# A change to a kernel

A Trainium2 kernel in raw Bass. Each change is traced through the code before it is run; then its result is given, and at the end why.

## The inputs

From the reference program:

~~~python
D_MODEL = 1024
BATCH = 1
SEQ = 256
DEPTH = 1
CHUNK = 64
HEAD_DIM = 64
N_HEADS_A = 8
N_HEADS_B = 8
D_A = N_HEADS_A * HEAD_DIM
D_B = N_HEADS_B * HEAD_DIM
D_MIX = D_A + D_B
N_LEFT_CHUNKS = 8
BAND_CHUNKS = N_LEFT_CHUNKS + 1
REL_CLIP = 128
Q_BLOCK = 128
D_FF = 2816
CONV_WIDTH = 3
LN_EPS = 1e-5
DEEPNORM_ALPHA = (2.0 * DEPTH) ** 0.25
DEEPNORM_BETA = (8.0 * DEPTH) ** -0.25
PROJ_COLS = 3 * D_A + N_HEADS_A + 3 * D_B
SPLITS = (D_A, 2 * D_A, 3 * D_A, 3 * D_A + N_HEADS_A,
          3 * D_A + N_HEADS_A + D_B, 3 * D_A + N_HEADS_A + 2 * D_B)
DEPTH_2 = 2
RET_HEADS = 4
RET_DK = 256
RET_DV = 512
RET_CHUNK = 128
MLA_HEADS = 8
MLA_NOPE = 128
MLA_ROPE = 64
MLA_V = 128
MLA_Q_RANK = 256
MLA_KV_RANK = 256
ATTN_Q_BLOCK = 128
MOBA_HEADS = 16
MOBA_DH = D_MODEL // MOBA_HEADS
MOBA_BLOCK = 256
MOBA_TOPK = 3
MOBA_Q_CHUNK = 32
ROPE_THETA = 10000.0
RMS_EPS = 1e-6
NEG = -1e30
DN_ALPHA = (2.0 * DEPTH_2) ** 0.25
DN_BETA = (8.0 * DEPTH_2) ** -0.25
N_ODD = DEPTH_2 // 2
def setup_inputs(seed=0):
    out = dict(first_inputs(seed))
    for name, value in second_inputs(seed + 1).items():
        if name != "x":
            out[name + "_2"] = value
    return out
def setup_inputs(seed=0):
    import zlib
    import numpy as np
    out = dict(_drawn_inputs(seed))
    spreads = {}
    factors = {'rel_bias': 3.554,
     'conv_b': 6.068,
     'ln2_b': 2.72,
     'q_norm_even_2': 8.0,
     'w_uq_even_2': 2.99,
     'kv_norm_even_2': 8.0}
    for name, (base, spread) in spreads.items():
        noise = np.random.default_rng([zlib.crc32(name.encode()), seed]).standard_normal(out[name].shape)
        drawn = base * np.exp(spread * noise) if base else spread * noise
        out[name] = __import__('jax').numpy.asarray(drawn.astype(out[name].dtype))
    for name, factor in factors.items():
        out[name] = (out[name] * factor).astype(out[name].dtype)
    return out
~~~

## The kernel

This version passes the check below. Parts that the changes do not touch are left out, as marked.

~~~python
from contextlib import ExitStack
import numpy as np
import concourse.bass as bass
from concourse import mybir
ALU = mybir.AluOpType
ACT = mybir.ActivationFunctionType
AX_X = mybir.AxisListType.X
F32 = mybir.dt.float32
F32R = mybir.dt.float32r
I32 = mybir.dt.int32
P = 128
S = 256
NT = S // P
D = 1024
KT = D // P
# ... lines 16 to 20 left out
AHEAD = 4
LATE = dict(out1=6, down=6, out2=6, out3=4)
TURN_WAIT = 4
HELD = 11
NEG = -1e30
LN_EPS = 1e-5
RMS_EPS = 1e-6
ALPHA1 = 2.0 ** 0.25
ALPHA2 = 4.0 ** 0.25
HD = 64
SCALE_64 = HD ** -0.5
SCALE_MLA = 192 ** -0.5
MAGIC = 12582912.0
TWO_PI = 6.283185307179586
PI_HALF = 1.5707963267948966
PI_SAFE = 3.1415925
C1 = 6.28125
C2 = float(np.float32(0.0019350051879882812))
C3 = TWO_PI - C1 - C2
QA, KA, VA, FA, QB, KB, VB = 0, 512, 1024, 1536, 1544, 2056, 2568
RQ, RK, RV, RG, MQ, MKV, MKR, MG = 0, 1024, 2048, 4096, 6144, 6400, 6656, 6720
def bank_of(first, x):
    return first + x if first >= 4 else (first + x) % 4
def chunks():
    out = []
    def add(name, kind, n_units, src, tiles, who, evac, pick, **kw):
        out.append(dict(name=name, kind=kind, n=n_units, src=src, tiles=tiles, who=who, evac=evac, pick=pick, **kw))
    k8 = list(range(KT))
    def cols(c0, n):
        return list(range(c0, c0 + n))
    def feat(name, c0, s, half):
        add(f"{name}{half}", "F", 2, "X", k8, "act", ("copy_feat", name[0], s, 2 * half, 2),
            ("w_in", None, cols(c0 + 256 * half, 256)))
    add("f", "F", 1, "X", k8, "dve", ("forget",), ("w_in", None, cols(FA, 8)), m=8)
    feat("kA", KA, 0, 0)
    feat("qA", QA, 0, 0)
    add("vA", "A", 4, "X", k8, "act", ("copy_tok", 0), ("w_in", None, cols(VA, 512)))
    feat("kA", KA, 0, 1)
    feat("qA", QA, 0, 1)
    feat("kB", KB, 1, 0)
    feat("qB", QB, 1, 0)
    add("vB", "A", 4, "X", k8, "act", ("copy_tok", 1), ("w_in", None, cols(VB, 512)))
    for unit in (2, 3):
        for name, c0 in (("k", KB), ("q", QB)):
            add(f"{name}B1{unit - 2}", "F", 1, "X", k8, "act", ("copy_feat", name, 1, unit, 1),
                ("w_in", None, cols(c0 + P * unit, P)))
    add("out1", "B", 8, "S", k8, "dve", ("norm", 0), ("w_out", k8, None))
    add("up01", "A", 4, "X", k8, "act", ("up_tok",),
        ("w_up", None, cols(0, P) + cols(DFF, P) + cols(P, P) + cols(DFF + P, P)), by_token=True)
    for j in range(2, FT):
        add(f"up{j}", "W", 2, "X", k8, "dve", ("conv", j),
            ("w_up", None, cols(P * j, P) + cols(DFF + P * j, P)))
    add("down", "B", FT, "S", list(range(FT)), "dve", ("norm", 1), ("w_down", list(range(FT)), None), in_job=True)
    even_perm = list(range(0, 256, 2)) + list(range(1, 256, 2))
    turn_perm = [32 * e + 16 * g + i for g in (0, 1) for e in (0, 1) for i in range(16)]
    def mla(half):
        for a in (0, 1):
            add(f"mg{half}{a}", "F", 2, "X", k8, "dve", ("gate", 0, a),
                ("w_in_even", None, cols(MG + 512 * half + 256 * a, 256)), after_job=16 + 4 * half, at=2 + a)
        heads = range(4 * half, 4 * half + 4)
        add(f"mlaq{half}", "Q1", 2, "S", [20, 21], "dve", ("mla_q", half),
            ("w_uq_even", [0, 1], [c for h in heads for c in cols(192 * h, 128)]
             + [192 * h + 128 + i for h in heads for i in turn_perm]), after_job=16 + 4 * half)
        add(f"mlakv{half}", "Q2", 2, "S", [22, 23], "act", ("mla_kv", half),
            ("w_ukv_even", [0, 1], [c for h in heads for c in cols(256 * h, 128)]
             + [c for h in heads for c in cols(256 * h + 128, 128)]), after_job=16 + 4 * half)
    def ret_qk(r):
        for name, c0 in (("k", RK), ("q", RQ)):
            add(f"r{name}{r}", "F", 2, "X", k8, "dve", ("rope", name, 1 - r // 2, 2 * (r % 2), 256),
                ("w_in_even", None, [c0 + 256 * r + c for c in even_perm]), after_job=24 * (r // 2))
    def ret_v(r):
        add(f"rv{r}", "A", 4, "X", k8, "dve", ("ret_v", r), ("w_in_even", None, cols(RV + 512 * r, 512)), by_token=r == 0)
    def ret_g(r):
        s = 1 - r % 2
        add(f"rg{r}", "A", 4, "X", k8, "dve", ("gate", s), ("w_in_even", None, cols(RG + 512 * r, 512)),
            after_ret=max(r - 1, 0), after_job=24 if r == 1 else 0)
    ret_v(0)
    add("mqkv", "A", 4, "X", k8, "dve", ("rms",), ("w_in_even", None, cols(MQ, 256) + cols(MKV, 256)), by_token=True)
    add("kpe", "F", 1, "X", k8, "dve", ("rope", "kpe", 0, 0, 64), ("w_in_even", None, [MKR + i for i in turn_perm]), at=0, m=HD, beside=True)
    mla(0)
    ret_qk(0)
    ret_qk(1)
    mla(1)
    ret_g(0)
    ret_v(1)
    ret_g(1)
    ret_qk(2)
    ret_qk(3)
    for r in (2, 3):
        ret_v(r)
        ret_g(r)
    add("out2", "B", 24, "S", list(range(24)), "dve", ("norm", 2), ("w_out_even", list(range(16, 24)) + list(range(16)), None), at=2)
    def moba_v(half):
        add(f"mv{half}", "A", 4, "X", k8, "act", ("copy_tok", 1 - half), ("w_in_odd", None, cols(2048 + 512 * half, 512)),
            after_ret=4, by_token=half == 0)
    def moba_qk(half, a):
        for name, c0 in (("k", 1024), ("q", 0)):
            add(f"m{name}{half}{a}", "F", 2, "X", k8, "dve", ("rope", name, 1 - half, 2 * a, 64),
                ("w_in_odd", None, [c0 + 512 * half + 256 * a + 64 * h + i for h in range(4) for i in turn_perm]), after_ret=4)
    def moba_gate(half, a):
        add(f"mgt{half}{a}", "F", 2, "X", k8, "dve", ("gate", 1 - half, a),
            ("w_in_odd", None, cols(3072 + 512 * half + 256 * a, 256)), after_ret=4)
    moba_v(0)
    moba_qk(0, 0)
    moba_gate(0, 0)
    moba_qk(0, 1)
    moba_gate(0, 1)
    moba_qk(1, 0)
    moba_qk(1, 1)
    moba_v(1)
    moba_gate(1, 0)
    moba_gate(1, 1)
    add("out3", "B", 8, "S", k8, "dve", ("norm", 3), ("w_out_odd", k8, None), at=2)
    width = dict(F=1, W=2, A=2, B=4, Q1=4, Q2=4)
    at, held, n_act, n_dve, u = 0, [None] * 4, 0, 0, 0
    for c, ch in enumerate(out):
        w = width[ch["kind"]]
        if ch.get("in_job"):
            ch["bank"], ch["before"] = 4, {}
        else:
            at = ch.get("at", (at + w - 1) // w * w % 4)
            banks = [bank_of(at, x) for x in range(w)]
            ch["bank"], ch["before"] = at, {b: held[b] for b in banks if held[b] is not None}
            for b in banks:
                held[b] = c
            at = (at + w) % 4
        ch["u0"] = u
        u += ch["n"]
        if ch["who"] == "act":
            n_act += 1
        else:
            n_dve += 1
        ch["count"] = n_act if ch["who"] == "act" else n_dve
    return out
CH = chunks()
BY = {ch["name"]: i for i, ch in enumerate(CH)}
PIECES = [(c, i) for c, ch in enumerate(CH) for i in range(ch["n"])]
NU = len(PIECES)
OVER = {}
for _first, _tiles, _before in (([("up01", 0), ("up01", 1), ("up01", 2), ("up01", 3)], (8, 12, 16, 20), None),
                                ([("rv0", _i) for _i in range(4)], (0, 4, 8, 12), "down"),
                                ([("mv0", _i) for _i in range(4)], (0, 4, 8, 12), "out2")):
    for (_c, _i), _t in zip(_first, _tiles):
        OVER[CH[BY[_c]]["u0"] + _i] = (_t, None if _before is None else CH[BY[_before]]["u0"] + 16)
RINGED = [u for u in range(NU) if u not in OVER]
RING_AT = {u: i for i, u in enumerate(RINGED)}
def slot_free(u):
    if u in OVER:
        return OVER[u][1]
    return RINGED[RING_AT[u] - RING] + 1 if RING_AT[u] >= RING else None
def piece_size(u):
# ... lines 172 to 174 left out
    return 512 if (CH[c]["kind"], i) == ("Q1", 1) else PIECE
JOBS = []
for h in range(8):
    JOBS.append(dict(kind="fox", s=0, h=h, qk=["f", f"kA{h // 4}", f"qA{h // 4}"], v="vA", g=None, tile=h // 2))
for h in range(8):
    u = "0" if h < 4 else f"1{h // 2 - 2}"
    JOBS.append(dict(kind="band", s=1, h=h, qk=[f"kB{u}", f"qB{u}"], v="vB", g=None, tile=4 + h // 2))
for h in range(8):
    JOBS.append(dict(kind="mla", s=0, h=h % 4, qk=["kpe", f"mlaq{h // 4}", f"mlakv{h // 4}"], v=f"mlakv{h // 4}",
                     g=f"mg{h // 4}{h // 2 % 2}", tile=h))
for h in range(16):
    JOBS.append(dict(kind="moba", s=1 - h // 8, h=h % 8, qk=[f"mk{h // 8}{h // 4 % 2}", f"mq{h // 8}{h // 4 % 2}"], v=f"mv{h // 8}",
# ... lines 187 to 189 left out
TJ = []
def new_t(src, dst, split, bank, needs, tiles=1):
    TJ.append(dict(src=src, dst=dst, split=split, bank=bank, needs=needs, tiles=tiles))
    return len(TJ) - 1
def plan():
    order, given, pending, turning = [], set(), [], []
    state = dict(hi=0, lo=0, credit=0)
# ... lines 197 to 199 left out
    def background():
        if pending and pending[0][0] <= given:
            _, steps, gives = pending.pop(0)
# ... lines 203 to 205 left out
    def require(names):
        while not names <= given:
            if not pending[0][0] <= given:
                given.update(name for name, _ in turning)
# ... lines 210 to 220 left out
    def evacuate(c):
        emit(("evac", c))
        if CH[c]["evac"][0] in ("rope", "mla_q"):
# ... lines 224 to 226 left out
    def run(name, rate, needs=lambda i: set(), early=0, between=(), tail=(), inside={}, first=0):
        c = BY[name]
        ch = CH[c]
        n = ch["n"]
        late = LATE.get(name, 0)
        halves = [(i, part) for part in (0, 1) for i in range(early)]
        halves += [(i, part) for i in range(max(early, first), n - late) for part in (0, 1)]
        halves += [(i, 0) for i in range(n - late, n) if late] + [(i, 1, nn) for nn in (0, 1) for i in range(n - late, n) if late]
        split_to(ch["u0"] + early + first)
        for x, half in enumerate(halves):
            i, part = half[:2]
            u = ch["u0"] + i
            require(needs(i))
            for st in inside.get(half, ()):
                emit(st)
            if between and half in ((early - 1, 0), (0, 1)):
                emit(between[half[1]])
            emit(("mm", ch["u0"] + i) + half[1:])
            if late and i == n - 1 and part == 0:
                emit(("norm_first", ch["evac"][1]))
            if late and half == (n - 1, 1, 0):
# ... lines 248 to 271 left out
            if x == len(halves) - 1 - (2 if late else 0):
                for st in tail:
                    emit(st)
            if x == len(halves) - 1:
                evacuate(c)
    def attention(jobs):
# ... lines 278 to 283 left out
        def by_four(q, p):
            s0 = [("scores", q)] + ([] if p is None else [("pv", p)]) + [("soft", q)]
            units = [s0, [("exp", q), ("soft", q + 1)], [("exp", q + 1), ("soft", q + 2)], [("exp", q + 2), ("soft", q + 3)],
                     [("exp", q + 3), ("norm", q)], [("norm", q + 1)], [("norm", q + 2)], [("norm", q + 3)]] + [[] for _ in range(3)]
            at = 6 if of == "L1" else 7
            for i in range(4):
                units[at + i].append(("pt", q + i))
            if of == "L3":
                units.append([])
            need, gives = [set() for _ in units], [set() for _ in units]
            need[0] = {name for x in range(q, q + 4) for name in JOBS[x]["qk"]}
            if p is not None:
                need[0] |= {JOBS[p]["v"]}
                units[4].insert(1, ("yout", p))
                need[4] |= gates(p) | gates(p + 2)
                units[5].append(("ylo", p))
                gives[5] |= done(p) | done(p + 2)
            pending.extend(zip(need, units, gives))
# ... lines 302 to 308 left out
        if of == "L1":
            for q in (0, 4, 8):
                by_four(q, q - 4 if q else None)
            for e in (12, 14):
                s0, s1, s2, s3 = [("scores", e)], [("exp", e), ("soft", e + 1)], [("exp", e + 1), ("norm", e)], [("norm", e + 1)]
                need, gives = [set(JOBS[e]["qk"] + JOBS[e + 1]["qk"]), set(), set(), set()], [set() for _ in range(4)]
# ... lines 315 to 336 left out
        pending.append((set(), [("exp", e + 1), ("soft", o), ("norm", e)], set()))
        pending.append((set(), [("exp", o), ("soft", o + 1), ("norm", e + 1)], set()))
        pending.append((set(), [("pt", e), ("pt", e + 1), ("exp", o + 1), ("norm", o)], set()))
        pending.append(({JOBS[e]["v"]}, [("pv", e), ("norm", o + 1)], set()))
# ... lines 341 to 346 left out
    def retention(r):
# ... lines 348 to 352 left out
        pending.extend((set(), [], set()) for _ in range(3))
# ... lines 354 to 356 left out
    def turn_x(base, t):
        return [("turn", new_t(("x", t, q), ("X", t, q), True, 2 * t + q, base)) for q in range(2)]
# ... lines 359 to 385 left out
    for name in ("kA0", "qA0", "vA"):
        run(name, 0, first=name == "kA0", inside={(2, 1): [("bias",)]} if name == "vA" else {})
    attention(range(0, 16))
    for name in ("kA1", "qA1", "kB0", "qB0", "vB", "kB10", "qB10", "kB11", "qB11"):
        run(name, 1.25 if "B1" in name else 1.2)
# ... lines 391 to 394 left out
    first = [("turn", new_t(("up", t), ("conv", t), False, t, t, 2)) for t in (0, 1)]
    first = [first[0], ("conv", 0), first[1], ("conv", 1), ("gelu", 0)]
    for j in range(2, FT + 2):
        if j < FT:
            run(f"up{j}", 0, tail=first if j == 2 else (),
# ... lines 400 to 470 left out
BANKS = dict(pt=lambda n: [pt_bank(n)], pv=lambda n: [out_bank(n)], turn=lambda n: [TJ[n]["bank"]],
# ... lines 472 to 492 left out
for _s in ORDER:
    if _s[0] == "turn":
        d = TJ[_s[1]]["dst"]
# ... lines 496 to 498 left out
        elif d[0] == "X":
# ... lines 500 to 505 left out
            _seen[("S", JOBS[_j]["tile"])] = ("y", _last_of // 2)
    elif _s[0] == "mm":
        FILLED[_s] = dict(_seen)
# ... lines 509 to 537 left out
def build(nc, t):
    with ExitStack() as ctx:
        def sb(name, shape, dt=F32):
            return ctx.enter_context(nc.sbuf_tensor(name, shape, dt))
        def sem(name):
            return ctx.enter_context(nc.semaphore(name))
# ... lines 544 to 546 left out
        X = sb("X", [P, KT, 2, S], F32R)
# ... lines 548 to 553 left out
        qT = [sb(f"qT{s}", [P, 4, S]) for s in (0, 1)]
        kT = [sb(f"kT{s}", [P, 4, S]) for s in (0, 1)]
# ... lines 556 to 569 left out
        acc = ctx.enter_context(nc.psum_tensor("acc", [P, 8, 512], F32))
        job = acc[:, 4:8, :]
# ... lines 572 to 575 left out
        X_hi, X_lo = X[:, :, 0, :], X[:, :, 1, :]
# ... lines 577 to 584 left out
        ang = qT[0][:, 0:2, :]
        turns = qT[0][:, 2:4, :]
        wrap = qT[1][:, 0:2, :]
        sin_arg = kT[0][:, 0:2, :]
        cos_arg = kT[0][:, 2:4, :]
# ... lines 590 to 614 left out
        evac_act, evac_dve = sem("evac_act"), sem("evac_dve")
# ... lines 616 to 646 left out
        ROPES = [c for c, ch in enumerate(CH) if ch["evac"][0] in ("rope", "mla_q")]
        GATE = [c for c, ch in enumerate(CH) if ch["evac"][0] == "gate"]
        POW = []
        for s_ in ORDER:
            if s_[0] == "norm_first":
                POW.append(("norm", s_[1], 0))
            elif s_[0] == "evac" and CH[s_[1]]["evac"][0] == "norm":
                POW.append(("norm", CH[s_[1]]["evac"][1], 1))
# ... lines 655 to 658 left out
        def chunk_waits(eng, c, banks):
            waits = {}
            for b in banks:
                if b not in CH[c]["before"]:
                    continue
                old = CH[CH[c]["before"][b]]
                kind = old["evac"][0]
                if bank_of(0, b - old["bank"]) < 2 and kind == "norm":
                    waits[pow_in] = POW.index(("norm", old["evac"][1], 0)) + 1
                elif b < 2 and kind == "mla_q":
                    waits[qn_copied] = 1 + old["evac"][1]
                elif b < 2 and kind == "mla_kv":
                    waits[kn_copied] = 1 + old["evac"][1]
                elif b == old["bank"] and kind == "rms":
                    waits[raw_copied] = 1
                else:
                    who = evac_act if old["who"] == "act" else evac_dve
                    waits[who] = max(waits.get(who, 0), old["count"])
            for who, n in waits.items():
                eng.wait_ge(who, n)
        def wait_chunk_evac(eng, name):
            ch = CH[BY[name]]
            eng.wait_ge(evac_act if ch["who"] == "act" else evac_dve, ch["count"])
# ... lines 682 to 707 left out
        def bank_free(eng, step):
            for before in BANK_BEFORE[step]:
                kind, n = before[0], before[-1]
                if kind == "mm" and n == 0:
                    eng.wait_ge(pow_in, POW.index(("norm", 1, 0)) + 1)
# ... lines 713 to 736 left out
        def _(sp):
# ... lines 738 to 777 left out
        def _(pe):
            def three(out, a_hi, a_lo, b_hi, b_lo, start, stop):
                nc.tensor.matmul(out, a_hi, b_hi, start=start, stop=False)
                nc.tensor.matmul(out, a_hi, b_lo, start=False, stop=False)
                return nc.tensor.matmul(out, a_lo, b_hi, start=False, stop=stop)
            def wait_operand(step, ch, keys):
                seen = FILLED[step]
                if ch["name"] == "down":
                    pe.wait_ge(h_lo, max(k[1] for k in keys) + 1)
                else:
                    of = [seen[k] for k in keys]
                    turns, ys = [SPLIT_RANK[n] for kind, n in of if kind == "turn"], [n for kind, n in of if kind == "y"]
                    if turns:
                        pe.wait_ge(t_lo, max(turns) + 1)
                    if ys:
                        pe.wait_ge(y_lo, max(ys) + 1)
            def mm(step):
                u, part, whole = step[1], step[2], len(step) == 3
                c, i = PIECES[u]
                ch = CH[c]
                hi, lo = (X_hi, X_lo) if ch["src"] == "X" else (S_hi, S_lo)
                wh, wl = home(u, "hi"), home(u, "lo")
                kind, b0, tiles = ch["kind"], ch["bank"], ch["tiles"]
                if u == DOWN:
                    bank_free(pe, step)
                if kind in ("Q1", "Q2"):
                    if part == 0:
                        chunk_waits(pe, c, (2 * i, 2 * i + 1))
                elif i == 0 and kind == "B":
                    chunk_waits(pe, c, [bank_of(b0, 2 * part + x) for x in (0, 1)])
                elif i == 0 and ch.get("by_token"):
                    chunk_waits(pe, c, (b0 + part,))
                elif i == 0 and part == 0:
                    chunk_waits(pe, c, range(b0, b0 + (2 if kind in ("A", "W") else 1)))
                if u == 1 and part == 0:
                    pe.wait_ge(half_lo, 1)
                elif u == 1 or part == 0:
                    pe.wait_ge(lo_done, u + 1)
                last = None
                if ch.get("beside"):
                    wait_operand(step, ch, [("X", tt, part) for tt in range(NT)])
                    for k in range(4 * part, 4 * part + 4):
                        w = slice(k * P, (k + 1) * P)
                        nc.tensor.matmul(acc[:, b0, 0:S], wh[:, w], hi[:, k, :], start=k == 0, stop=False)
                        last = nc.tensor.matmul(acc[:, b0, 0:S], wh[:, w], lo[:, k, :], start=False, stop=k == KT - 1)
                elif kind == "F":
                    m = ch.get("m", P)
                    wait_operand(step, ch, [("X", tt, part) for tt in range(NT)])
                    for k in range(4 * part, 4 * part + 4):
                        w = slice(k * m, (k + 1) * m)
                        last = three(acc[0:m, b0, i * S:(i + 1) * S], wh[:, w], wl[:, w], hi[:, k, :], lo[:, k, :],
                                     k == 0, k == KT - 1)
                elif kind == "W":
                    wait_operand(step, ch, [("X", tt, part) for tt in range(NT)])
                    for k in range(4 * part, 4 * part + 4):
                        w = slice(k * P, (k + 1) * P)
                        nc.tensor.matmul(acc[:, b0 + i, :], wh[:, w], X[:, k, :, :], start=k == 0, stop=False)
                        last = nc.tensor.matmul(acc[:, b0 + i, 0:S], wl[:, w], X_hi[:, k, :], start=False, stop=k == KT - 1)
                elif ch.get("by_token"):
                    tt = part
                    wait_operand(step, ch, [("X", tt, 2 * i // 4)])
                    for e in range(2):
                        x = 2 * i + e
                        w = slice(e * 512, (e + 1) * 512)
                        last = three(acc[:, b0 + tt, :], hi[:, x, tt * P:(tt + 1) * P], lo[:, x, tt * P:(tt + 1) * P],
# ... lines 843 to 845 left out
                elif kind == "A":
                    x = 2 * i + part
                    k = tiles[x]
                    wait_operand(step, ch, [("X", tt, k // 4) for tt in range(NT)])
                    w = slice(part * 512, (part + 1) * 512)
                    for tt in range(NT):
                        last = three(acc[:, b0 + tt, :], hi[:, k, tt * P:(tt + 1) * P], lo[:, k, tt * P:(tt + 1) * P],
                                     wh[:, w], wl[:, w], x == 0, x == len(tiles) - 1)
                elif kind == "B":
                    k, tt = tiles[i], part
                    wait_operand(step, ch, [("X", tt, k // 4)] if ch["src"] == "X" else [("S", k)])
                    for nn in range(2) if whole else [step[3]]:
                        w = slice(nn * 512, (nn + 1) * 512)
                        last = three(acc[:, bank_of(b0, tt * 2 + nn), :], hi[:, k, tt * P:(tt + 1) * P],
# ... lines 860 to 864 left out
                elif i == 0:
                    wait_operand(step, ch, [("S", k) for k in tiles])
                    for f in (2 * part, 2 * part + 1):
                        for x, k in enumerate(tiles):
                            w = slice(x * 512 + f * P, x * 512 + f * P + P)
                            last = three(acc[:, b0 + f // 2, (f % 2) * S:(f % 2 + 1) * S], wh[:, w], wl[:, w],
                                         hi[:, k, :], lo[:, k, :], x == 0, x == 1)
                elif kind == "Q1":
                    for x, k in enumerate(tiles):
                        w = slice(x * 256 + part * P, x * 256 + part * P + P)
                        last = three(acc[:, b0 + 2, part * S:(part + 1) * S], wh[:, w], wl[:, w], hi[:, k, :], lo[:, k, :],
                                     x == 0, x == 1)
                else:
                    for x, k in enumerate(tiles):
                        w = slice(x * 512, x * 512 + 512)
                        last = three(acc[:, b0 + 2 + part, :], hi[:, k, part * P:(part + 1) * P],
# ... lines 881 to 883 left out
            def scores_by_four(step):
# ... lines 885 to 893 left out
                for tt, nk in ((0, P), (1, S)):
                    for j in heads:
                        h = JOBS[j]["h"]
                        rows = slice(64 * (h % 2), 64 * (h % 2) + 64)
                        last = nc.tensor.matmul(logits(j)[tt], qT[s][rows, h // 2, tt * P:(tt + 1) * P], kT[s][rows, h // 2, 0:nk],
# ... lines 899 to 901 left out
            def scores(step):
# ... lines 903 to 913 left out
                for tt, nk in ((0, P), (1, S)):
# ... lines 915 to 917 left out
                    for part in parts:
                        first, final = part == parts[0], part == parts[-1]
                        for i in heads:
                            h = JOBS[i]["h"]
                            dst = logits(i)[tt]
                            rows = slice(64 * (h % 2), 64 * (h % 2) + 64)
                            if part == "nope":
                                a, b = qT[s][:, h, q], kT[s][:, h, 0:nk]
                            elif part == "pe":
                                a, b = qpeT[rows, h // 2, q], kpeT[rows, 0, 0:nk]
                            else:
                                a, b = qT[s][rows, h // 2, q], kT[s][rows, h // 2, 0:nk]
                            last[i] = nc.tensor.matmul(dst, a, b, start=first, stop=final)
# ... lines 931 to 940 left out
            def pv(step):
# ... lines 942 to 953 left out
                else:
                    for tt, q0, b0, n in ((0, 0, 0, S), (1, P, S, P)):
                        for i in range(4 if four(j) else 2):
                            v = slice((h + i) * HD, (h + i + 1) * HD)
                            last = nc.tensor.matmul(out_of(j, i)[i % 2 * HD:(i % 2 + 1) * HD, q0:q0 + n], vv[s][:, tt, v],
                                                    ptbuf(j + i)[:, b0:b0 + n], start=tt == 0, stop=tt == 1)
                last.then_inc(o_ready, 2 if four(j) else 1)
            def turn(step):
# ... lines 962 to 966 left out
                if kind == "x":
                    _, tt, q = tj["src"]
# ... lines 969 to 991 left out
            def ret_s(step):
# ... lines 993 to 997 left out
                for e in range(2):
                    nc.tensor.matmul(job[:, 0, 0:S], kT[s][:, b + e, 0:P], qT[s][:, b + e, :], start=e == 0, stop=e == 1)
                for e in range(2):
                    last = nc.tensor.matmul(job[:, 0, S:S + P], kT[s][:, b + e, P:S], qT[s][:, b + e, P:S],
# ... lines 1002 to 1013 left out
            def warm(n):
                if n == 0:
                    pe.wait_ge(half_ready, 1)
                for _ in range((3, 1)[n]):
                    nc.tensor.matmul(acc[:, 3, 0:256], rtmp[:, 1, 256:256 + P], rtmp[:, 1, 256:512], start=True, stop=True)
# ... lines 1019 to 1035 left out
        def low_beside(u):
            c, _ = PIECES[u]
# ... lines 1038 to 1054 left out
        def rope_dest(c):
# ... lines 1056 to 1060 left out
            return (qT if e[1] == "q" else kT)[e[2]][:, e[3]:e[3] + 2, :]
# ... lines 1062 to 1068 left out
        def t_dest(n):
            tj = TJ[n]
            d, p = tj["dst"], place(n)
            if d[0] == "X":
                _, tt, q = d
# ... lines 1074 to 1082 left out
        def _(act):
            def split(u):
# ... lines 1085 to 1088 left out
                if low_beside(u):
                    high, _, src = beside(u)
                    nc.scalar.activation(high, src, ACT.Copy).then_inc(hi_done, 1)
                    return
                nc.scalar.activation(home(u, "hi")[:, 0:n], raw[:, u % RAW, 0:n], ACT.Copy).then_inc(hi_done, 1)
            def taps(j, up):
                if j == 0:
                    act.wait_ge(conv_in, 16)
                if j >= 2:
                    act.wait_ge(h_done, j - 1)
                return [nc.scalar.activation(conv[j % 2][:, i, :], up[:, i * S:(i + 1) * S], ACT.Identity,
                                             scale=cvp[:, 2, i, j:j + 1], bias=cvp[:, 3, i, j:j + 1]) for i in range(2)]
            def turn(n):
                if TJ[n]["src"][0] == "up":
                    act.wait_ge(t_ready, RANK[n] + 1)
                    first, last = taps(TJ[n]["src"][1], place(n))
                    first.then_inc(t_hi, 1)
                    last.then_inc(tap_act, 1)
                    return
                hi, _, src = t_dest(n)
                act.wait_ge(t_ready, RANK[n] + 1)
                nc.scalar.activation(hi, src, ACT.Copy).then_inc(t_hi, 1)
            def evac(c):
                ch = CH[c]
                e, b0 = ch["evac"], ch["bank"]
                kind = e[0]
                if ch.get("beside"):
                    wait_acc(act, c)
                    for a, b in ((0, HD), (HD, 0)):
                        last = nc.scalar.activation(halves_of(c)[a:a + HD, :], acc[b:b + HD, b0, 0:S], ACT.Copy)
                    last.then_inc(kpe_turned, 1)
                    return
                if kind in ("rope", "norm"):
                    return
                if kind in ("mla_q", "mla_kv"):
                    act.wait_ge(w_used, ch["u0"] + 1)
                elif kind not in ("conv", "rms"):
                    wait_acc(act, c)
                if kind != "conv":
                    after_waits(act, ch)
                if kind == "copy_feat":
                    _, which, s, first, units = e
                    dst = (qT if which == "q" else kT)[s][:, first:first + units, :]
                    nc.scalar.activation(dst, acc[:, b0, 0:units * S].rearrange("p (a s) -> p a s", a=units), ACT.Copy)\
                        .then_inc(evac_act, 1)
                elif kind == "up_tok":
                    nc.scalar.activation(rot[:, :, :], acc[:, b0:b0 + 2, :], ACT.Copy).then_inc(evac_act, 1)
                elif kind == "ret_v":
                    nc.scalar.activation(ret_values(e[1])[0], acc[:, b0:b0 + 2, :], ACT.Copy).then_inc(rv_hi, 1)
                elif kind == "copy_tok":
                    nc.scalar.activation(vv[e[1]][:, :, :], acc[:, b0:b0 + 2, :], ACT.Copy).then_inc(evac_act, 1)
                elif kind == "mla_kv":
                    nc.scalar.activation(kT[0][:, :, :], acc[:, b0:b0 + 2, :].rearrange("p b (a s) -> p (b a) s", a=2), ACT.Copy)\
                        .then_inc(kn_copied, 1)
                    wait_acc(act, c)
                    nc.scalar.activation(vv[0][:, :, :], acc[:, b0 + 2:b0 + 4, :], ACT.Copy).then_inc(evac_act, 1)
                elif kind == "mla_q":
                    nc.scalar.activation(qT[0][:, :, :], acc[:, b0:b0 + 2, :].rearrange("p b (a s) -> p (b a) s", a=2), ACT.Copy)\
                        .then_inc(qn_copied, 1)
                elif kind == "gate" and len(e) == 3:
                    nc.scalar.activation(gateT[:, e[1], 2 * e[2]:2 * e[2] + 2, :],
                                         acc[:, b0, :].rearrange("p (a s) -> p a s", a=2), ACT.Tanh, scale=0.5).then_inc(th_done, 1)
                elif kind == "gate":
                    nc.scalar.activation(gate[:, e[1], :, :], acc[:, b0:b0 + 2, :], ACT.Tanh, scale=0.5).then_inc(th_done, 1)
                elif kind == "rms":
                    act.wait_ge(evac_dve, ch["count"])
                    for x in range(2):
                        last = nc.scalar.activation(qpeT[:, x, :], latent[:, 1, x * 256:(x + 1) * 256],
                                                    ACT.Square, accum_out=ssq[:, 2 + x:3 + x])
                    last.then_inc(sq_done, 1)
                elif kind == "forget":
                    wait_chunk_evac(act, "f")
                    for i, (a, f, kw) in enumerate(((0, ACT.Abs, {}), (1, ACT.Exp, dict(scale=-1.0)),
                                                    (1, ACT.Ln, dict(bias=1.0)))):
                        nc.scalar.activation(fox[:, 1, :], fox[:, a, :], f, **kw).then_inc(ln_ready, 1)
                        act.wait_ge(ln_ready, i + 1)
                elif kind == "conv":
# ... lines 1166 to 1169 left out
                    nc.scalar.activation(rtmp[:, j % 2, :].rearrange("p (i s) -> p i s", i=2), acc[:, b0:b0 + 2, S:2 * S], ACT.Copy)\
# ... lines 1171 to 1181 left out
            def pt(j):
# ... lines 1183 to 1189 left out
                nc.scalar.activation(ptbuf(j), job[:, pt_bank(j), 0:3 * P], ACT.Copy).then_inc(pt_copied, 1)
            def yout(j):
                hi, _, y = y_dest(j)
                n = 2 if four(j) else 1
                if JOBS[j]["g"]:
                    act.wait_ge(y_done, j // 2 + n - 8)
                    nc.scalar.activation(hi, y, ACT.Copy).then_inc(y_hi, n)
                else:
                    act.wait_ge(o_ready, j // 2 + n)
                    nc.scalar.activation(hi, outs_of(j), ACT.Copy).then_inc(y_hi, n)
            def up_taps(j):
                act.wait_ge(evac_dve, CH[BY[f"up{j}"]]["count"])
                taps(j, rtmp[:, j % 2, :])[1].then_inc(tap_act, 1)
            def ret_hi(r):
# ... lines 1204 to 1206 left out
                nc.scalar.activation(ph[:, 0, :], ptb[:, r % 2, :], ACT.Copy).then_inc(rp_hi, 1)
            def latent_0():
                ch = CH[BY["mqkv"]]
                act.wait_ge(tile_done, 1)
                nc.scalar.activation(latent[:, 0, :], acc[:, ch["bank"], :], ACT.Copy).then_inc(raw_copied, 1)
# ... lines 1212 to 1215 left out
            def norm_rest(q):
                v = slice(q * 512, (q + 1) * 512)
                act.wait_ge(mean_off, q + 1)
                act.wait_ge(pow_done, POW.index(("norm", 3, 0)) + 1)
                nc.scalar.activation(res[:, 0, v], res[:, 0, v], ACT.Copy, scale=rstd[:, 0:1]).then_inc(rest_scaled, 1)
# ... lines 1221 to 1223 left out
            def h_split(j):
                act.wait_ge(h_done, j + 1)
                nc.scalar.activation(S_hi[:, j, :], hh[j % 2], ACT.Copy).then_inc(h_hi, 1)
# ... lines 1227 to 1230 left out
            for step in ORDER:
                if step == ("split_hi", 1, 0):
                    act.wait_ge(half_landed, 16)
                    nc.scalar.activation(w_hi[:, 1, 0:512], raw[:, 1, 0:512], ACT.Copy).then_inc(half_hi, 1)
                elif step == ("split_hi", 1):
                    act.wait_ge(landed[1], 16)
                    nc.scalar.activation(w_hi[:, 1, 512:1024], raw[:, 1, 512:1024], ACT.Copy).then_inc(hi_done, 1)
# ... lines 1238 to 1269 left out
        def _(dve):
# ... lines 1271 to 1291 left out
            def rope(c):
# ... lines 1293 to 1296 left out
                x = acc[:, bank, 0:nt * S].rearrange("p (k s) -> p k s", k=nt)
                if r == 0:
                    dve.wait_ge(tab_done, 1)
                if ch.get("beside"):
                    dve.wait_ge(kpe_turned, 1)
                    both = halves_of(c)
                    nc.vector.tensor_tensor(both, both, acc[:, ch["bank"], 0:S], ALU.add).then_inc(evac_dve, 1)
                    dve.wait_ge(evac_dve, ch["count"])
                    x = both.unsqueeze(1)
# ... lines 1306 to 1317 left out
                    link(turned)
                else:
                    turned.then_inc(evac_dve, 1)
                    dve.wait_ge(evac_dve, ch["count"])
                if wide:
                    nc.vector.tensor_tensor(out[:, 0, :], out[:, 0, :], part[:, 0, :], ALU.subtract)
                    nc.vector.tensor_tensor(out[:, 1, :], out[:, 1, :], part[:, 1, :], ALU.add).then_inc(rope_done, 1)
                else:
                    link(nc.vector.tensor_tensor(part, part, tab[:, 1, 0, :].unsqueeze(1).to_broadcast([P, nt, S]), ALU.mult))
                    nc.vector.tensor_tensor(out, out, part, ALU.add).then_inc(rope_done, 1)
            def convolve(j, up):
                dve.wait_ge(tap_act, j + 1)
                for lag in (1, 2):
                    for i in range(2):
                        o = conv[j % 2][:, i, lag:S]
                        last = nc.vector.scalar_tensor_tensor(o, up[:, i * S:i * S + S - lag], cvp[:, 2 - lag, i, j:j + 1], o,
                                                              ALU.mult, ALU.add)
                    if lag == 1:
                        link(last)
                return last
            def evac(c):
                ch = CH[c]
                e, b0 = ch["evac"], ch["bank"]
                kind = e[0]
                if ch["who"] != "dve":
                    return
                wait_acc(dve, c)
                if kind != "conv":
                    after_waits(dve, ch)
                if kind in ("rope", "mla_q"):
                    rope(c)
                elif kind == "gate" and len(e) == 3:
                    dve.wait_ge(th_done, GATE.index(c) + 1)
                    g = gateT[:, e[1], 2 * e[2]:2 * e[2] + 2, :]
                    nc.vector.scalar_tensor_tensor(g, g, 1.0, acc[:, b0, :].rearrange("p (a s) -> p a s", a=2),
                                                   ALU.add, ALU.mult).then_inc(evac_dve, 1)
                elif kind == "gate":
                    dve.wait_ge(th_done, GATE.index(c) + 1)
                    nc.vector.scalar_tensor_tensor(gate[:, e[1], :, :], gate[:, e[1], :, :], 1.0, acc[:, b0:b0 + 2, :],
                                                   ALU.add, ALU.mult).then_inc(evac_dve, 1)
                elif kind == "ret_v":
                    hi, lo = ret_values(e[1])
                    dve.wait_ge(rv_hi, e[1] + 1)
                    nc.vector.tensor_tensor(lo, acc[:, b0:b0 + 2, :], hi.bitcast(F32), ALU.subtract).then_inc(evac_dve, 1)
                elif kind == "norm":
                    norm_last(c)
                elif kind == "rms":
                    nc.vector.tensor_copy(latent[:, 1, :], acc[:, b0 + 1, :])\
                        .then_inc(evac_dve, 1)
                    dve.wait_ge(evac_dve, ch["count"])
                    dve.wait_ge(raw_copied, 1)
                    dve.wait_ge(sq_done, 1)
                    dve.wait_ge(rg_in, 16)
                    nc.vector.tensor_scalar(rstd_in[:, 0:4], ssq, 1.0 / 256, RMS_EPS, ALU.mult, ALU.add).then_inc(pow_in, 1)
                    dve.wait_ge(pow_done, POW.index(("rms",)) + 1)
                    for tt in range(NT):
                        for x in range(2):
                            v = slice(x * 256, (x + 1) * 256)
                            last = nc.vector.scalar_tensor_tensor(latent[:, tt, v], latent[:, tt, v],
                                                                  rstd[:, 2 * tt + x:2 * tt + x + 1], rgain[:, v],
                                                                  ALU.mult, ALU.mult)
                        last.then_inc(mn_ready, 1)
                elif kind == "forget":
                    dve.wait_ge(bf_in, 16)
                    nc.vector.tensor_scalar(fox[:, 0, :], acc[0:8, b0, 0:S], bforget, None, ALU.add).then_inc(evac_dve, 1)
                elif kind == "conv":
                    both = rtmp[:, e[1] % 2, :].rearrange("p (i s) -> p i s", i=2)
                    dve.wait_ge(half_copied, e[1] - 1)
                    nc.vector.tensor_tensor(both, both, acc[:, b0:b0 + 2, 0:S], ALU.add).then_inc(evac_dve, 1)
            def forgotten():
                wait_chunk_evac(dve, "f")
                dve.wait_ge(ln_ready, 3)
                link(nc.vector.scalar_tensor_tensor(fox[:, 2, :], fox[:, 0, :], 0.0, fox[:, 1, :], ALU.min, ALU.subtract))
                dve.wait_ge(half_ready, 1)
                link(nc.vector.tensor_tensor_scan(fox[:, 0, :], fox[:, 3, :], fox[:, 2, :], 0.0, ALU.mult, ALU.add))
                nc.vector.tensor_scalar(fox[:, 2, :], fox[:, 0, :], -1.0 / SCALE_64, None, ALU.mult).then_inc(cum_ready, 1)
            def fox_mask():
                dve.wait_ge(cum_out, 16 * 2)
                dve.wait_ge(const_in, 16)
                tri = const("causal")[:, 0:P].unsqueeze(1).to_broadcast([P, 4, P])
                for i in range(2):
                    nc.vector.tensor_tensor(corner[:, 4 * i:4 * i + 4, :], forgot[i][:, :, 0:P], tri, ALU.add)
                    last = nc.vector.tensor_tensor(forgot[i][:, :, P:S], forgot[i][:, :, P:S], tri, ALU.add)
                link(last)
            def rel_bias():
                dve.wait_ge(bias_in, 16)
                dve.wait_ge(const_in, 16)
                band = const("band").unsqueeze(1).to_broadcast([P, 8, P])
                nc.vector.tensor_scalar(bias[:, :, 0:P], bias[:, :, 0:P], 1.0 / SCALE_64, None, ALU.mult)
                link(nc.vector.scalar_tensor_tensor(bias[:, :, P:S], bias[:, :, P:S], 1.0 / SCALE_64, band, ALU.mult, ALU.add))
            def soft(j):
                jb = JOBS[j]
                b = row(j)
                dve.wait_ge(sc_ready, j // 4 * 4 + 4 if four(j) else j + 1)
                if four(j) and j % 4 == 2 and j >= 4:
                    dve.wait_ge(o_ready, j // 4 * 2)
                if j >= 4:
                    dve.wait_ge(pt_ready, j - 3)
                x = probs(j)
                sc = logits(j)
# ... lines 1418 to 1420 left out
                first, rest = const("causal")[:, 0:P], const("causal")[:, P:3 * P]
                if jb["kind"] == "band":
                    first, rest = bias[:, jb["h"], P:S], bias[:, jb["h"], :]
                elif jb["kind"] == "fox":
                    first, rest = corner[:, jb["h"], :], forgot[jb["h"] // 4][:, jb["h"] % 4, :]
                nc.vector.tensor_tensor_reduce(x[:, 0:P], sc[0], first, -scale, 3e38, ALU.add, ALU.min, neg_max[:, b, 0:1])
                nc.vector.tensor_tensor_reduce(x[:, P:3 * P], sc[1], rest, -scale, 3e38, ALU.add, ALU.min,
                                               neg_max[:, b, 1:2]).then_inc(max_done, 1)
            def norm(j):
# ... lines 1430 to 1436 left out
            def yout(j):
# ... lines 1438 to 1440 left out
                _, _, y = y_dest(j)
# ... lines 1442 to 1477 left out
            def norm_sum(c, tt, q):
                ch = CH[c]
                last = nc.vector.scalar_tensor_tensor(
                    res[:, tt, q * 512:(q + 1) * 512], res[:, tt, q * 512:(q + 1) * 512],
                    ALPHA1 if ch["evac"][1] < 2 else ALPHA2, acc[:, bank_of(ch["bank"], 2 * tt + q), :], ALU.mult, ALU.add)
                if (tt, q) == (1, 1):
                    last.then_inc(evac_dve, 1)
                    dve.wait_ge(evac_dve, ch["count"])
# ... lines 1486 to 1502 left out
            def norm_mean(l, tt, q):
                v = slice(q * 512, (q + 1) * 512)
                dve.wait_ge(ln_g_in, 16 * (l + 1))
                last = nc.vector.scalar_tensor_tensor(res[:, tt, v], res[:, tt, v], mv[:, tt, 0:1], gb[:, 1, v],
# ... lines 1507 to 1511 left out
            def norm_scale(l, tt, q):
                v = slice(q * 512, (q + 1) * 512)
                dve.wait_ge(ln_b_in, 16 * (l + 1))
                dve.wait_ge(pow_done, POW.index(("norm", l, tt)) + 1)
# ... lines 1516 to 1548 left out
            for step in ORDER:
# ... lines 1550 to 1570 left out
                elif step[0] == "norm":
                    norm(step[1])
# ... lines 1573 to 1598 left out
        def _(pool):
# ... lines 1600 to 1610 left out
            for step in ORDER:
                if step[0] == "evac":
                    e = CH[step[1]]["evac"]
                    if e[0] == "norm":
                        power(("norm", e[1], 1), 1, 2)
# ... lines 1616 to 1625 left out
                elif step[0] == "norm_first":
                    power(("norm", step[1], 0), 0, 1)
# ... lines 1628 to 1651 left out
def lay_out(inputs):
    a = {k: np.asarray(v) for k, v in inputs.items()}
    w = np.zeros((NU, P, PIECE), np.float32)
    for u, (c, i) in enumerate(PIECES):
        ch = CH[c]
# ... lines 1657 to 1662 left out
        kind = ch["kind"]
        if kind in ("F", "W"):
            block = m[:, :, i * P:i * P + ch.get("m", P)]
        elif kind == "A":
            block = m[2 * i:2 * i + 2]
        elif kind == "B":
# ... lines 1669 to 1674 left out
    at = np.minimum(P + np.arange(P)[:, None] - np.arange(S)[None, :], 128) + 128
# ... lines 1676 to 1702 left out
~~~

## The check

Each version is built for the chip and then run in the instruction-level simulator with its race detector on. The run must end, and the outputs must be finite and agree with the reference within bounds. A version can fail by a data race, a semaphore race, a deadlock, NaN or inf, wrong values, a read of memory that it has not written, or a refusal by the build. The simulator fills memory that was never written with NaN and refuses most reads of bytes that still belong to an earlier tile.

## Change 1, to the kernel above

~~~diff
--- before.py
+++ after.py
@@ -1383,7 +1383,7 @@
                 elif kind == "conv":
                     both = rtmp[:, e[1] % 2, :].rearrange("p (i s) -> p i s", i=2)
                     dve.wait_ge(half_copied, e[1] - 1)
-                    nc.vector.tensor_tensor(both, both, acc[:, b0:b0 + 2, 0:S], ALU.add).then_inc(evac_dve, 1)
+                    nc.vector.tensor_tensor(both, acc[:, b0:b0 + 2, S:2 * S], acc[:, b0:b0 + 2, 0:S], ALU.add).then_inc(evac_dve, 1)
             def forgotten():
                 wait_chunk_evac(dve, "f")
                 dve.wait_ge(ln_ready, 3)
~~~

### Trace

1. There is one hunk, in the DVE `evac`, branch `conv`. The first input of `tensor_tensor` changes from `both` (SBUF, `rtmp[:, e[1] % 2, :]`) to `acc[:, b0:b0 + 2, S:2 * S]` (PSUM). The second input `acc[:, b0:b0 + 2, 0:S]`, the output `both`, the wait on `half_copied` and the increment of `evac_dve` stay. The memory touched is PSUM banks b0 and b0+1 and one half of `rtmp`.

2. Shapes. `rtmp[:, j % 2, :]` rearranged with i=2 is [128, 2, 256]. With S = 256, the new operand takes columns 256 to 511 of two banks, also [128, 2, 256]. The second input is [128, 2, 256] over columns 0 to 255. All three agree, fp32 throughout, and each bank's 512 columns are not exceeded.

3. Who writes columns 256 to 511? For kind `W`, `nc.tensor.matmul(acc[:, b0 + i, :], wh[:, w], X[:, k, :, :], ...)` streams X high and X low, 2 × 256 = 512 columns. Columns 0 to 255 get wh·X_hi plus the later wl·X_hi, and columns 256 to 511 get wh·X_lo. For j=2, i=0 fills b0 and i=1 fills b0+1, k 0 to 7. Both new operand regions are written, so NaN from unwritten memory is not in play. Arithmetically the intended sum is the old one, since ACT's copy was of the same `acc[:, b0:b0 + 2, S:2 * S]`.

4. Does DVE read before the matmuls end? `wait_acc(dve, c)` precedes the branch. Its body is left out, but the old instruction already read columns 0 to 255 of those same banks behind it. The last matmul of the chunk in each bank follows the ones that write the high columns, and the Trainium skill's TensorE page says matmuls complete in program order. The new region is therefore finished with the old one.

5. Could DVE meet ACT in the bank? ACT's branch copies `acc[:, b0:b0 + 2, S:2 * S]` into `rtmp[:, j % 2, :]`, and DVE waits `half_copied` for `e[1] - 1`: 1 at j=2, 2 at j=3, and FT-2 at j=FT-1. FT is 2816/128 = 22, so the last is 20. The copy's increment line is omitted, but its name and the count match one per `conv` chunk. The wait still precedes the add, so neither the bank pair nor the write-after-write on `rtmp` comes loose. That question closes on `dve.wait_ge(half_copied, e[1] - 1)`.

6. Does the accumulator get reused too early? `chunk_waits` makes a later chunk wait `evac_dve` at `old["count"]`, and that increment is still on the instruction that now performs both PSUM reads. The ACT tap reader waits `evac_dve` at the chunk's count before reading `rtmp[:, j % 2, :]`. No semaphore count changes, so no hang or semaphore race arises.

7. Are the new operands legal for VectorE? In the old line, one input was SBUF `both` and one was PSUM. In the new line, in0 and in1 are both tensors in `acc`, which is `nc.psum_tensor("acc", ...)`. The PSUM page of the Trainium skill states that a VectorE instruction may take at most one tensor input from PSUM, and that the chip given two reads the second as zeros with no error. The exemptions are pointer scalars and the match-value pairs; `tensor_tensor` is neither. This explains the ACT copy to SBUF in front of the add.

8. What would follow if the instruction were let through with silicon behaviour? The second input is the main product, wh·X_hi + wl·X_hi, and it would be zero. `both` would keep only wh·X_lo, a tiny residue, for every up-chunk j from 2 to 21. The gated feed-forward values would be finite and far off. That is the later form of the same fault.

9. Other VectorE places are untouched: the forget, gate and norm adds each keep one PSUM tensor input. The hunk violates the operand rule at 20 instructions, all emitted at build time on every schedule.

10. Weighing: ordering, shapes, initialisation and counts all hold. The single fault is two PSUM tensor inputs in one VectorE instruction, an operand combination the hardware does not allow. The build meets it before any run, so refusal ranks first. The Trainium skill does not say that the builder checks it; unguarded, wrong values would be next. The forecast is that the build refuses the kernel.

Verdict before the run: the build refuses it (chance of passing: 13 in 100).

### Result

The version was refused by the build.

~~~text
AssertionError: tensor_tensor: in0 and in1 cannot both be in PSUM; an instruction reads at most one non-scalar input from PSUM (copy one to SBUF first)
  line 1700, in kernel: build(nc, t)
  line 1269, in build: @block.vector
  line 1563, in _: evac(step[1])
  line 1386, in evac: nc.vector.tensor_tensor(both, acc[:, b0:b0 + 2, S:2 * S], acc[:, b0:b0 + 2, 0:S], ALU.add).then_inc(evac_dve, 1)
~~~

## Why change 1 failed

Another version passed the same check. Against the failing version (the hunks that bear on the fault; 7 others are left out):

~~~diff
--- before.py
+++ after.py
@@ -1383,7 +1383,7 @@
                 elif kind == "conv":
                     both = rtmp[:, e[1] % 2, :].rearrange("p (i s) -> p i s", i=2)
                     dve.wait_ge(half_copied, e[1] - 1)
-                    nc.vector.tensor_tensor(both, acc[:, b0:b0 + 2, S:2 * S], acc[:, b0:b0 + 2, 0:S], ALU.add).then_inc(evac_dve, 1)
+                    nc.vector.tensor_tensor(both, both, acc[:, b0:b0 + 2, 0:S], ALU.add).then_inc(evac_dve, 1)
             def forgotten():
                 wait_chunk_evac(dve, "f")
                 dve.wait_ge(ln_ready, 3)
~~~

The changed line in the DVE `evac`, branch `conv`, passes `acc[:, b0:b0 + 2, S:2 * S]` as in0 and `acc[:, b0:b0 + 2, 0:S]` as in1. Both are views of `acc`, which is made by `nc.psum_tensor("acc", [P, 8, 512], F32)`. The rule that decides the case is in the message: `tensor_tensor` cannot have in0 and in1 both in PSUM, since an instruction reads at most one non-scalar input from there. The Trainium skill's page on PSUM states the same limit for VectorE.

The assertion is raised while `build` emits the DVE stream, at a `conv` evacuation. Most likely this is the one for `up2`, the first that `ORDER` should reach, though the message does not name the chunk. No wait or semaphore value plays a part.

The passing version has `nc.vector.tensor_tensor(both, both, acc[:, b0:b0 + 2, 0:S], ALU.add)` again. In0 is then `rtmp` in SBUF, filled by ACT's Copy from columns S to 2S of the same banks, and the wait on `half_copied` orders that copy before the add. The sum is the intended one and one PSUM tensor input remains, so the fault is cured and not merely hidden from the check.

On a chip. The build refuses this version, so no program exists and nothing reaches a chip.

The trace in hindsight. The forecast was right. Step 7 decided it: both inputs are tensors in `acc`, and neither exemption covers `tensor_tensor`. The recount agrees: FT = 2816/128 = 22, j from 2 to 21 gives 20 instructions, and the last `half_copied` wait is for 20. The assertion stops at the first of those it reaches. Step 4 rested on the left-out body of `wait_acc`, and step 5 on the left-out increment of `half_copied`; neither bears on the refusal. The message settles the doubt left in step 10, whether the builder checks this rule. The values in step 8 were not run.

To carry over. When a VectorE two-tensor instruction gets an operand redirected to skip a staging copy, check where both tensor inputs live: at most one may be in PSUM, even if shapes, waits and arithmetic all hold.
